# A change to a kernel

A Trainium2 kernel in Tile. Each change is traced through the code before it is run; then its result is given, and at the end why.

## The inputs

From the reference program:

~~~python
D_MODEL = 1024
BATCH = 1
SEQ = 512
DEPTH = 1
DEC_BATCH = 8
DEC_SEQ = 8
PAST_LEN = 4096
PAGE_SIZE = 128
SSM_INNER = D_MODEL
SSM_HEAD_DIM = 64
SSM_HEADS = SSM_INNER // SSM_HEAD_DIM
SSM_GROUPS = 2
SSM_STATE = 128
SSM_CONV = 4
SSM_CHUNK = 64
SSM_CONV_DIM = SSM_INNER + 2 * SSM_GROUPS * SSM_STATE
ML_HEADS = 4
ML_V_DIM = D_MODEL // ML_HEADS
ML_QK_DIM = ML_V_DIM // 2
ML_INNER = ML_HEADS * ML_V_DIM
ML_QK_WIDTH = ML_HEADS * ML_QK_DIM
ML_CHUNK = 64
MIX_WIDTH = SSM_INNER + ML_INNER
IN_WIDTH = SSM_INNER + SSM_CONV_DIM + SSM_HEADS + 2 * ML_QK_WIDTH + ML_INNER + 2 * ML_HEADS + ML_INNER
N_MEM = 256
X_HEADS = 4
X_HEAD_DIM = D_MODEL // X_HEADS
X_WIDTH = X_HEADS * X_HEAD_DIM
FFN_HIDDEN = ((8 * D_MODEL + 3 * 256 - 1) // (3 * 256)) * 256
EPS = 1e-6
kernel_name = 'hymba_ssd_mlstm_memxattn_step'
~~~

The reference program's inputs, by name, type and shape:

~~~text
x_prompt: float32 [1, 512, 1024]
x_sample: float32 [8, 8, 1024]
mem_prompt: float32 [1, 256, 1024]
state_ssm: float32 [1, 8, 16, 64, 128]
state_conv: float32 [1, 8, 3, 1536]
state_mlstm_c: float32 [1, 8, 4, 128, 256]
state_mlstm_n: float32 [1, 8, 4, 128]
state_mlstm_m: float32 [1, 8, 4]
cache_mem_k: float32 [1, 8, 256, 4, 256]
cache_mem_v: float32 [1, 8, 256, 4, 256]
g_pre_mix: float32 [1, 1024]
w_in: float32 [1, 1024, 5656]
conv_w: float32 [1, 4, 1536]
conv_b: float32 [1, 1536]
dt_bias: float32 [1, 16]
a_log: float32 [1, 16]
d_skip: float32 [1, 16]
g_ssm_out: float32 [1, 1024]
b_igate: float32 [1, 4]
b_fgate: float32 [1, 4]
g_mlstm_out: float32 [1, 1024]
w_out: float32 [1, 2048, 1024]
g_post_mix: float32 [1, 1024]
g_mem: float32 [1, 1024]
w_mem_k: float32 [1, 1024, 1024]
w_mem_v: float32 [1, 1024, 1024]
g_pre_x: float32 [1, 1024]
w_xq: float32 [1, 1024, 1024]
w_xo: float32 [1, 1024, 1024]
g_post_x: float32 [1, 1024]
g_pre_ffn: float32 [1, 1024]
w_gate: float32 [1, 1024, 2816]
w_up: float32 [1, 1024, 2816]
w_down: float32 [1, 2816, 1024]
g_post_ffn: float32 [1, 1024]
~~~

## The kernel

This version passes the check below. Parts that the changes do not touch are left out, as marked.

~~~python
from contextlib import ExitStack
import ml_dtypes
import numpy as np
import concourse.bacc as bacc
import concourse.bass as bass
import concourse.tile as tile
from concourse import mybir
from concourse.bass_utils import run_bass_kernel_spmd
F32 = mybir.dt.float32
F32R = mybir.dt.float32r
BF16 = mybir.dt.bfloat16
AF = mybir.ActivationFunctionType
# ... lines 13 to 15 left out
P = 128
T = 576
TP = 512
TS = 64
# ... lines 20 to 51 left out
for _name, _w in [("maskp", 128), ("masks", 64), ("sel", 16)]:
# ... lines 53 to 71 left out
def _const16():
# ... lines 73 to 75 left out
    s["maskp"][:] = np.where(i[:, None] <= i[None, :], 0.0, NEG)
    j = np.arange(TS)
    s["masks"][:TS] = np.where((j[:, None] // 8 == j[None, :] // 8) & (j[:, None] <= j[None, :]), 0.0, NEG)
    for k in (0, 32, 64):
        for h in range(16):
            s["sel"][k + h, h] = 1.0
# ... lines 82 to 93 left out
def build(nc, tc, ctx, I, O):
    V, A, G, S, TE = nc.vector, nc.scalar, nc.gpsimd, nc.sync, nc.tensor
    mm = TE.matmul
# ... lines 97 to 110 left out
    def MP(name="m"):
        return pa.tile([P, 512], F32, name=name, tag="a")
# ... lines 113 to 123 left out
    def C16(k):
        a, b = _c16[k]
        return c16[:, a:b]
# ... lines 127 to 159 left out
        (eng or V).tensor_tensor(lo, src, hi.bitcast(F32), op=ALU.subtract)
        return c
    products = []
    def gemm(ps, units, xh, xl, t0, n, k0=0, k1=None, order=None, late=0):
# ... lines 164 to 182 left out
    def rstd_cols(ssq, chunks, name, d=1024.0, alloc=None):
        nch = len(chunks)
        ps = (alloc or BP)("ps_ss")
        for j in range(nch):
            for i, t_ in enumerate(ssq):
                ssq_mm.append(mm(ps[:, j:j + 1], t_[:, chunks[j][0]:chunks[j][0] + P], ones, start=i == 0,
                                 stop=i == len(ssq) - 1, skip_group_check=True))
# ... lines 190 to 194 left out
    def turned_cols(ssq, chunks, name, d=1024.0, alloc=None):
        nch, nt = len(chunks), min(3, len(chunks))
        ps = (alloc or BP)("ps_ss")
        s = nv.tile([P, nch], F32, name=name + "_s", tag="nt_a", bufs=2)
        for j in range(nt, nch):
            c = 3 * P + j
            ssq_mm.append(mm(ps[:, c:c + 1], ssq[:, chunks[j][0]:chunks[j][0] + P], ones, start=True, stop=True,
                             skip_group_check=True))
# ... lines 203 to 214 left out
        V.tensor_tensor(a, y, y, op=ALU.mult)
        V.scalar_tensor_tensor(a, a, -0.5, v, op0=ALU.mult, op1=ALU.mult)
        rops.append(V.scalar_tensor_tensor(r, a, 1.5, y, op0=ALU.add, op1=ALU.mult))
        return r
    def rstd_rows(rc, chunks, out, alloc=None, copy=None):
        for c0 in range(0, len(chunks), 3):
# ... lines 221 to 224 left out
            for j, (t0, n) in enumerate(part):
                rows.append(TE.transpose(ps[:, t0 - b:t0 - b + n], rc[:n, c0 + j:c0 + j + 1].to_broadcast([n, P]),
# ... lines 227 to 249 left out
    sel = C16("sel")
# ... lines 251 to 266 left out
    psw = MP("ps_warm")
    for _ in range(NWARM):
        mm(psw[:, 0:256], wz[:, 0:128], wz, start=True, stop=True, skip_group_check=True)
# ... lines 270 to 274 left out
    for k in range(KT):
# ... lines 276 to 282 left out
        if k == 0:
            with tc.issue_after(xd.ins), tc.high_priority(offset=300):
                A.activation(sp.tile([P, 1], F32, name="one"), wz[:, 0:1], AF.Exp)
# ... lines 286 to 299 left out
    ps0 = [[GP("ps_in")[:, :n] for _, n in HALVES], [GP("ps_in")[:, :256], MP("ps_in")[:, :320]]]
# ... lines 301 to 315 left out
    ps0.append([MP("ps_in")[:, :n] for _, n in HALVES])
# ... lines 317 to 361 left out
    bcp = stb.enter_context(tc.tile_pool(name="bcp", bufs=1, reuse_waits="tile"))
    bc = bcp.tile([P, 4, T], F32, name="bc")
    cdup = bcp.tile([16, 2, TS], F32, name="cdup")
    cumst = bcp.tile([80, T], BF16, name="cumst")
    ncum = bcp.tile([P, 4, 16], F32, name="ncum")
# ... lines 367 to 374 left out
    A.activation(mcol, PAR("alog"), AF.Exp)
    V.tensor_scalar(mcol, mcol, -1.0, None, op0=ALU.mult)
    def gate_tile():
# ... lines 378 to 382 left out
        for t0, n in HALVES:
            ps = GP("ps_in")[:, :n]
            for k in range(KT):
                mm(ps[0:104, :], h3[:, k, 0:104], U(k, t0, n), start=k == 0, stop=k == KT - 1, skip_group_check=True)
                mm(ps[0:40, :], h3[:, k, 0:40], UL(k, t0, n), start=False, stop=k == KT - 1, skip_group_check=True)
# ... lines 388 to 392 left out
            A.activation(xc, xc, AF.Identity, bias=gb[0:40, :], scale=C32("sgn")[0:40, :])
# ... lines 394 to 399 left out
    def conv_tile(j, dst):
# ... lines 401 to 425 left out
        A.activation(ac[:, 0:600], cb[:, 0:600], AF.Identity, scale=PAR("convw", 4 * j), bias=PAR("convb", j))
# ... lines 427 to 454 left out
    A.activation(e1, e1, AF.Exp, scale=-1.0)
    pl = row("pl", 36)
    V.tensor_scalar(pl, e1, L1P[9], None, op0=ALU.mult)
    for k in range(8, -1, -1):
        V.scalar_tensor_tensor(pl, pl, L1P[k], e1, op0=ALU.add, op1=ALU.mult)
    V.scalar_tensor_tensor(pl, x36, 0.0, pl, op0=ALU.max, op1=ALU.add)
    la = row("la", 36)
    V.tensor_scalar(la, pl, mcol[0:36, :], None, op0=ALU.mult)
    cum = row("cum", 36)
    V.tensor_tensor_scan(cum, rmask, la, 0.0, op0=ALU.mult, op1=ALU.add)
    r4 = slice(32, 36)
    r1 = row("r1", 100)
    with tc.issue_after(pows[0].ins):
        G.memset(r1, 0.0)
    A.copy(r1[0:16, :], cum[0:16, :])
    A.copy(r1[32:48, :], pl[0:16, :])
    i2, mrw, mp = row("i2"), row("mrw", tag="xg"), row("mp", tag="pl")
    l2, gpr = row("l2", tag="e1"), row("gpr", tag="rmask")
    G.tensor_copy(l2[r4, :], la[r4, :])
    G.memset(l2[r4, TP:T:8], NEG)
    G.tensor_copy(i2[r4, :], ig[r4, :])
    m0 = PAR("m0")[r4, :]
    V.tensor_tensor(i2[r4, TP:T:8], la[r4, TP:T:8], m0, op=ALU.add)
    V.tensor_tensor(i2[r4, TP:T:8], i2[r4, TP:T:8], ig[r4, TP:T:8], op=ALU.max)
    V.tensor_tensor_scan(mrw[r4, :], l2[r4, :], i2[r4, :], 0.0, op0=ALU.add, op1=ALU.max)
    G.memset(mp[r4, 0:128], 0.0)
    V.tensor_copy(mp[r4, 128:512].rearrange("p (c t) -> p c t", t=128),
                  mrw[r4, 0:384].rearrange("p (c t) -> p c t", t=128)[:, :, 127:128].to_broadcast([4, 3, 128]))
    V.tensor_copy(mp[r4, 512:576].rearrange("p (c t) -> p c t", t=8), m0.unsqueeze(2).to_broadcast([4, 8, 8]))
    sx = row("sx", tag="la")
    V.tensor_tensor(sx[r4, :], cum[r4, :], mrw[r4, :], op=ALU.subtract)
    sx_done = V.tensor_tensor(sx[r4, :], sx[r4, :], mp[r4, :], op=ALU.add)
    V.tensor_tensor(gpr[r4, :], ig[r4, :], cum[r4, :], op=ALU.subtract)
    V.tensor_tensor(gpr[r4, :], gpr[r4, :], mp[r4, :], op=ALU.subtract)
    r2 = row("r2", 4, tag="i2")
    A.copy(r1[64:68, :], gpr[r4, :])
    A.copy(r1[96:100, :], sx[r4, :])
    A.copy(r2, mrw[r4, :])
    V.tensor_copy(cdup, cum[0:16, TP:T].unsqueeze(1).to_broadcast([16, 2, TS]))
    A.copy(mrow, r2[:, TP:T])
    btt, d1t = row("btt", 48, BF16, tag="ig"), row("d1t", 48, tag="e1")
    for st_, src, n in ((cumst, cum[0:16, :], 16), (sxst, sx[r4, :], 4)):
        b0 = 32 if n == 4 else 0
        bt, d1 = btt[b0:b0 + n, :], d1t[b0:b0 + n, :]
        G.memset(st_, 0.0)
        V.tensor_copy(bt, src)
        A.copy(st_[0:n, :], bt)
        with tc.issue_after(sx_done.ins):
            V.tensor_tensor(d1, src, bt, op=ALU.subtract)
        V.tensor_copy(bt, d1)
        A.copy(st_[32:32 + n, :], bt)
        V.tensor_tensor(d1, d1, bt, op=ALU.subtract)
        A.copy(st_[64:64 + n, :], d1)
    with tc.issue_after(products[140].ins), tc.high_priority(offset=1000):
        psc = MP("ps_ct")
        for c in range(4):
            TE.transpose(psc[:, c * 104:c * 104 + 100], r1[:, c * P:(c + 1) * P], ident[0:100, 0:100])
            TE.transpose(psc[:, c * 104 + 100:c * 104 + 104], r2[:, c * P:(c + 1) * P], ident[0:4, 0:4])
        A.copy(CT[:, 0:4, :], psc[:, 0:416].rearrange("p (c k) -> p c k", c=4))
        psc = MP("ps_ct2")
        TE.transpose(psc[:TS, 0:100], r1[:, TP:T], ident[0:100, 0:100])
        TE.transpose(psc[:TS, 100:104], r2[:, TP:T], ident[0:4, 0:4])
        A.copy(CT[:TS, 4, :], psc[:TS, 0:104])
        pse = MP("ps_en")
        mm(pse[:, 0:416], C32("e127"), CT[:, 0:4, :].rearrange("p c k -> p (c k)"), start=True, stop=True)
        en = pse[:, 0:416].rearrange("p (c k) -> p c k", c=4)
        V.tensor_tensor(wend[:, 0:4, :], en[:, :, 0:16], CT[:, 0:4, 0:16], op=ALU.subtract)
        V.tensor_tensor(wendm[:, 0:4, :], en[:, :, 96:100], CT[:, 0:4, 64:68], op=ALU.add)
        A.activation(decp, en[:, :, 0:16], AF.Exp)
        A.activation(scalem, en[:, :, 96:100], AF.Exp)
        pse = MP("ps_en2")
        mm(pse[:TS, 0:104], C32("esamp")[:TS, :], CT[:TS, 4, :], start=True, stop=True)
        V.tensor_tensor(wend[:TS, 4, :], pse[:TS, 0:16], CT[:TS, 4, 0:16], op=ALU.subtract)
        V.tensor_tensor(wendm[:TS, 4, :], pse[:TS, 96:100], CT[:TS, 4, 64:68], op=ALU.add)
        A.activation(wend[:, 0:4, :], wend[:, 0:4, :], AF.Exp)
        A.activation(wendm[:, 0:4, :], wendm[:, 0:4, :], AF.Exp)
        A.activation(wend[:TS, 4, :], wend[:TS, 4, :], AF.Exp)
        wd = A.activation(wendm[:TS, 4, :], wendm[:TS, 4, :], AF.Exp)
        with tc.issue_after(wd.ins):
            A.activation(expnm, CT[:, 0:4, 100:104], AF.Exp, scale=-1.0)
        V.tensor_scalar(ncum, CT[:, 0:4, 0:16], -1.0, None, op0=ALU.mult)
    S.dma_start(O["mo"][:, 0:1], r2[:, 511:512])
    S.dma_start(O["mo"][:, 1:9], r2[:, 519:576:8])
    stgp.close()
    y = xs
# ... lines 540 to 545 stand in the diff
        ps = MP("ps_bt")
        for c in range(4):
            TE.transpose(ps[:, c * P:(c + 1) * P], Bt[:, c * P:(c + 1) * P], ident)
        btok = sd.tile([P, 4, P], F32, name="btok", tag="btok")
        A.copy(btok, ps.rearrange("p (c k) -> p c k", c=4))
        ps = MP("ps_cb")
        for c in range(4):
# ... lines 553 to 560 stand in the diff
            for j in range(4):
                TE.transpose(ps[:, j * P:(j + 1) * P], xs[:, g * 4 + j, c * P:(c + 1) * P], ident)
            xd = sd.tile([P, 8, 64], F32, name="xdt", tag="xdt", bufs=4)
            V.tensor_tensor(xd, ps.rearrange("p (h k) -> p h k", h=8),
                            CT[:, c, 32 + 8 * g:40 + 8 * g].unsqueeze(2).to_broadcast([P, 8, 64]), op=ALU.mult)
            xdt.append(xd)
            xe = sd.tile([P, 8, 64], F32, name="xe", tag="xe", bufs=1)
            G.tensor_tensor(xe, xd, wend[:, c, 8 * g:8 * g + 8].unsqueeze(2).to_broadcast([P, 8, 64]), op=ALU.mult)
            ps = MP("ps_h")
            states.append(mm(ps, btok[:, c, :], xe.rearrange("p h k -> p (h k)"), start=True, stop=True))
            h = sd.tile([P, 8, 64], F32, name="hs", tag="hs", bufs=4)
            p3 = ps.rearrange("p (h k) -> p h k", h=8)
            if c == 0:
                V.tensor_copy(h, p3)
            else:
                G.tensor_tensor(h, hs[c], decp[:, c, 8 * g:8 * g + 8].unsqueeze(2).to_broadcast([P, 8, 64]), op=ALU.mult)
                V.tensor_tensor(h, h, p3, op=ALU.add)
            hs.append(h)
        S.dma_start(O["ssmp"][:, g * 512:(g + 1) * 512], hs[4].rearrange("p h k -> p (h k)"))
# ... lines 580 to 585 stand in the diff
                psb = MP("ps_l")
# ... lines 587 to 596 stand in the diff
            for c in range(4):
                for k in (1, 0):
# ... lines 599 to 610 stand in the diff
                   Ct[:, c * P:(c + 1) * P], start=True, stop=True, skip_group_check=True)
            V.tensor_tensor(ec, ec, psn[:, 0:384], op=ALU.mult)
            V.scalar_tensor_tensor(y[:, jj, 0:TP], xs[:, jj, 0:TP], PAR("dskip", jj), psi, op0=ALU.mult, op1=ALU.add)
            G.tensor_tensor(y[:, jj, P:TP], y[:, jj, P:TP], ec, op=ALU.add)
    inner, outer, exps, mults = [], [], [], []
    ssd_prompt(0)
    ssd_prompt(1)
    def stacks(pool, a, b, hb, nb=1):
        r, o = slice(32 * hb, 32 * hb + 32), slice(32 - 32 * hb, 64 - 32 * hb)
        l = slice(64, 96)
        sa_ = pool.tile([96, a.shape[-1]], F32R, name="sta", tag="sta", bufs=nb)
        sb_ = pool.tile([96, b.shape[-1]], F32R, name="stb", tag="stb", bufs=nb)
        A.copy(sa_[r, :], a[r, :])
        A.copy(sa_[o, :], a[r, :])
        V.tensor_tensor(sa_[l, :], a[r, :], sa_[r, :].bitcast(F32), op=ALU.subtract)
        A.copy(sb_[r, :], b[r, :])
        V.tensor_tensor(sb_[o, :], b[r, :], sb_[r, :].bitcast(F32), op=ALU.subtract)
        A.copy(sb_[l, :], b[r, :])
        return sa_, sb_
    st2 = ExitStack()
    sd = st2.enter_context(tc.tile_pool(name="ssds", bufs=1, side="right", reuse_waits="tile"))
    vt4_ = SL(2, "vt4", F32, (P, 4608))
    masks8 = C16("masks")[:TS, :].unsqueeze(1).to_broadcast([TS, 8, TS])
    xdts = sd.tile([TS, 16, 64], F32, name="xdts", tag="t4", bufs=4)
    xes = sd.tile([TS, 16, 64], F32, name="xes", tag="t4", bufs=4)
    btk = vt4_[:TS, 4128:4384].rearrange("p (g k) -> p g k", g=2)
    for g in range(2):
        ps = BP("ps_xts")
        with tc.issue_after(states[0].ins):
            for j in range(4):
                TE.transpose(ps[:TS, j * P:(j + 1) * P], xs[:, g * 4 + j, TP:T], ident)
        V.tensor_tensor(xdts[:, 8 * g:8 * g + 8, :], ps[:TS, :].rearrange("p (h k) -> p h k", h=8),
                        CT[:TS, 4, 32 + 8 * g:40 + 8 * g].unsqueeze(2).to_broadcast([TS, 8, 64]), op=ALU.mult)
    ps = BP("ps_bts")
    for g in range(2):
        TE.transpose(ps[:TS, g * P:(g + 1) * P], bc[:, g, TP:T], ident)
    A.copy(btk, ps[:TS, 0:256].rearrange("p (g k) -> p g k", g=2))
    G.tensor_tensor(xes, xdts, wend[:TS, 4, :].unsqueeze(2).to_broadcast([TS, 16, 64]), op=ALU.mult)
    cpad = sd.tile([P, 2, NB, 32], F32, name="cpad")
    G.memset(cpad, 0.0)
    for g in range(2):
        for hb in range(2):
            dst = cpad[:, g, 4 * hb:4 * hb + 4, :].rearrange("p b t -> p (b t)")
            src = bc[:, 2 + g, TP + 32 * hb:TP + 32 * hb + 32]
            for b in range(4):
                G.tensor_copy(dst[:, b * 40:b * 40 + 8], src[:, b * 8:b * 8 + 8])
    decs = vt4_[:, 4384:4512].rearrange("p (h b) -> p h b", h=16)
    psi = BP("ps_yis")
    for g in range(2):
        psb = BP("ps_ls")
        pb3 = psb.rearrange("p (h t) -> p h t", h=8)
        for h in range(8):
            mm(psb[:, h * TS:(h + 1) * TS], sel[:80, 8 * g + h:8 * g + h + 1].to_broadcast([80, P]), cumst[:, TP:T],
               start=h == 0, stop=h == 7, skip_group_check=True)
        A.activation(decs[:, 8 * g:8 * g + 8, :], pb3[:, :, 7:TS:8], AF.Exp)
        lm = sd.tile([TS, 8, TS], F32, name="lms", tag="ts", bufs=1)
        V.tensor_tensor(lm, pb3[:TS], CT[:TS, 4, 8 * g:8 * g + 8].unsqueeze(2).to_broadcast([TS, 8, TS]), op=ALU.subtract)
        G.tensor_tensor(lm, lm, masks8, op=ALU.add)
        A.activation(lm, lm, AF.Exp)
        pcb = BP("ps_cbs")
        mm(pcb[:TS, :TS], bc[:, g, TP:T], bc[:, 2 + g, TP:T], start=True, stop=True)
        V.tensor_tensor(lm, lm, pcb[:TS, :TS].unsqueeze(1).to_broadcast([TS, 8, TS]), op=ALU.mult)
        for h in range(8):
            k, j = h % 2, (8 * g + h) // 2
            mm(psi[64 * k:64 * k + 64, j * TS:(j + 1) * TS], xdts[:, 8 * g + h, :], lm[:, h, :], start=True, stop=True,
               skip_group_check=True)
    yds = sd.tile([P, 8, TS], F32, name="yds", tag="ts", bufs=1)
    G.tensor_tensor(yds, xs[:, :, TP:T], PAR("dskip").unsqueeze(2).to_broadcast([P, 8, TS]), op=ALU.mult)
    V.tensor_tensor(y[:, :, TP:T], yds, psi.rearrange("p (j t) -> p j t", j=8), op=ALU.add)
    ps = BP("ps_eg")
    TE.transpose(ps[:, 0:16], cdup.rearrange("p a t -> p (a t)"), ident[:16, :16])
    ecg = sd.tile([P, 8], F32, name="ecg")
    A.activation(ecg[0:64, :], ps[0:64, 0:8], AF.Exp)
    A.activation(ecg[64:128, :], ps[64:128, 8:16], AF.Exp)
    psh = BP("ps_hs")
    added = []
    hbs = [stacks(sd, btk.rearrange("p g k -> p (g k)"), xes.rearrange("p h k -> p (h k)"), hb, 2) for hb in range(2)]
    for b in range(4):
        hns = [sd.tile([P, 16, 64], F32, name="h0", tag="t4", bufs=4) for _ in range(2)]
        for hb in range(2):
            S.dma_start(hns[hb], I["h0"][4 * hb + b])
        for g in range(2):
            for hb in (1, 0):
                q = 32 * (2 * g + hb)
                mm(psh[q:q + 32, :], cpad[:, g, 4 * hb + b, :],
                   hns[hb][:, 8 * g:8 * g + 8, :].rearrange("p h k -> p (h k)"),
                   start=b == 0, stop=b == 3, skip_group_check=True)
        for hb in range(2):
            bb, hn, (bst, xst) = 4 * hb + b, hns[hb], hbs[hb]
            bm = sd.tile([96, 256], F32R, name="bm", tag="bm", bufs=1)
            A.activation(bm, bst.bitcast(F32), AF.Copy, scale=C32("bmask")[:96, b:b + 1])
            with tc.issue_after(mults[7].ins) if b == 2 else ExitStack():
                G.tensor_tensor(hn, hn, decs[:, :, bb:bb + 1].to_broadcast([P, 16, 64]), op=ALU.mult)
# ... lines 704 to 709 left out
    yin = sd.tile([P, 8, 64], F32, name="yin", tag="ts", bufs=1)
    V.tensor_tensor(yin, psh.rearrange("p (h k) -> p h k", h=8), ecg.unsqueeze(2).to_broadcast([P, 8, 64]), op=ALU.mult)
    ps = BP("ps_yt")
# ... lines 713 to 728 left out
    def gemm_tok(src, xh_, xl_, chunks, evac, cut=CUT, units=None):
        units = units or [split_w(src[:, i, :], cut=cut) for i in range(2)]
        ps = GP("ps_v")
        for c, (t0, n) in enumerate(chunks):
            for k in range(KT):
# ... lines 734 to 737 left out
                mm(o, ah, hi[:, j:j + 256], start=k == 0, stop=False, skip_group_check=True)
                mm(o, al, hi[:, j:j + 256], start=False, stop=False, skip_group_check=True)
                m = mm(o, ah, lo[:, j:j + 256], start=False, stop=k == KT - 1, skip_group_check=True)
        evac(0, ps)
        return m
    def values(g):
# ... lines 744 to 746 left out
        def product(ps, a, b, **kw):
# ... lines 748 to 750 left out
            with tc.issue_after(steps_[-1][1].ins):
                mm(ps, a, b, skip_group_check=True, **kw)
        def products(u, c, first, last):
# ... lines 754 to 770 left out
            if n == TS:
                o = vts[:TS, 2 * g:2 * g + 2, 0:256]
                with tc.issue_after(exps[13].ins) if g else ExitStack():
# ... lines 774 to 802 left out
        V.tensor_tensor(d, d, ex, op=ALU.max)
# ... lines 804 to 807 left out
        V.tensor_tensor(v, d, d, op=ALU.mult)
        V.tensor_tensor(v, v, ss, op=ALU.mult)
        V.tensor_scalar(v, v, 1.0 / 256.0, EPS, op0=ALU.mult, op1=ALU.add)
        G.tensor_tensor(yy, v, C32("nhalf")[:, :n4], op=ALU.pow)
        V.tensor_tensor(a, yy, yy, op=ALU.mult)
        V.scalar_tensor_tensor(a, a, -0.5, v, op0=ALU.mult, op1=ALU.mult)
        V.scalar_tensor_tensor(a, a, 1.5, yy, op0=ALU.add, op1=ALU.mult)
        V.tensor_tensor(a, a, d, op=ALU.mult)
        return a
    for h in range(4):
        q, k = qk[:, h, :], qk[:, 4 + h, :]
        psb = MP("ps_d")
        mm(psb, sel[:68, h:h + 1].to_broadcast([68, P]), sxst[:, 0:TP], start=True, stop=True)
        qs = mp_.tile([P, 384], F32, name="qs", tag="qs", bufs=2)
        A.activation(qs, psb[:, P:TP], AF.Exp)
        G.tensor_tensor(qs, qs, q[:, P:TP], op=ALU.mult)
        dm = mp_.tile([P, 512], F32, name="dm", tag="dm", bufs=2)
        for c in range(4):
            V.scalar_tensor_tensor(dm[:, c * P:(c + 1) * P], psb[:, c * P:(c + 1) * P], CT[:, c, 64 + h:65 + h],
                                   C16("maskp"), op0=ALU.add, op1=ALU.add)
        A.activation(dm, dm, AF.Exp)
        pss = MP("ps_s")
        for c in range(4):
            mm(pss[:, c * P:(c + 1) * P], k[:, c * P:(c + 1) * P], q[:, c * P:(c + 1) * P], start=True, stop=True,
               skip_group_check=True)
        V.tensor_tensor(dm, dm, pss, op=ALU.mult)
        psk = MP("ps_k")
# ... lines 835 to 837 left out
        V.tensor_tensor(kw, psk.rearrange("p (c k) -> p c k", c=4), wendm[:, 0:4, h:h + 1].to_broadcast([P, 4, P]),
                        op=ALU.mult)
        num = mp_.tile([P, 4, 257], F32, name="num", tag="num", bufs=2)
        for c in range(4):
            psn = MP("ps_n")
# ... lines 843 to 846 left out
            psc = MP("ps_c")
# ... lines 848 to 860 left out
        for dv in range(2):
            pst = MP("ps_ht")
# ... lines 863 to 867 left out
    psb = BP("ps_ds")
    pb3 = psb[:, 0:256].rearrange("p (h t) -> p h t", h=4)
    for h in range(4):
        mm(psb[:, h * TS:(h + 1) * TS], sel[:68, h:h + 1].to_broadcast([68, P]), sxst[:, TP:T], start=h == 0, stop=h == 3,
           skip_group_check=True)
    es = vt4_[:, 4128:4384].rearrange("p (h t) -> p h t", h=4)
    A.activation(es, pb3, AF.Exp)
    masks4 = C16("masks")[:TS, :].unsqueeze(1).to_broadcast([TS, 4, TS])
    ds_ = ms.tile([TS, 4, TS], F32, name="ds_")
    V.tensor_tensor(ds_, pb3[:TS], CT[:TS, 4, 64:68].unsqueeze(2).to_broadcast([TS, 4, TS]), op=ALU.add)
    G.tensor_tensor(ds_, ds_, masks4, op=ALU.add)
    A.activation(ds_, ds_, AF.Exp)
    pss = BP("ps_ss")
    for h in range(4):
        mm(pss[:TS, h * TS:(h + 1) * TS], qk[:, 4 + h, TP:T], qk[:, h, TP:T], start=True, stop=True, skip_group_check=True)
# ... lines 883 to 892 left out
    V.tensor_tensor(kws, psk[:TS, :].rearrange("p (h k) -> p h k", h=4),
                    wendm[:TS, 4, :].unsqueeze(2).to_broadcast([TS, 4, P]), op=ALU.mult)
    for hb in range(2):
# ... lines 896 to 898 left out
        for h in range(4):
            mm(psn[32 * h:32 * h + 32, 0:257], ds_[r, h, r], vt[4][r, h, 0:257], start=True, stop=False,
               tile_position=(32 * hb, 32 * h), skip_group_check=True)
        for b in range(4):
# ... lines 903 to 905 left out
            for h in range(4):
                mm(psn[32 * h:32 * h + 32, 0:257], qpad[:, h, bb, :], c0[:, h, 0:257], start=False, stop=b == 3,
                   skip_group_check=True)
# ... lines 909 to 920 left out
        V.tensor_tensor(m4, C32("m4")[:4, :].rearrange("p (h t) -> p h t", h=4),
                        mrow[:, r].unsqueeze(1).to_broadcast([4, 4, 32]), op=ALU.mult)
# ... lines 923 to 925 left out
        A.activation(ex, psx[:, 0:1], AF.Exp, scale=-1.0)
# ... lines 927 to 937 left out
    def z_evac(j):
        def ev(t0, n, ps):
            t = tmp()[:, 0:n]
            with tc.issue_after(mults[15].ins) if t0 and j == 0 else ExitStack():
# ... lines 942 to 949 left out
    split_behind.update({22: (mults[13],), 23: (exps[13], mults[13]), 24: (exps[15], mults[15])})
# ... lines 951 to 1005 left out
    V.tensor_tensor(ogs, ogs, ghalf.unsqueeze(2).to_broadcast([P, KT, TS]), op=ALU.mult)
# ... lines 1007 to 1011 left out
    pn.append(ctx.enter_context(tc.tile_pool(name="pn", bufs=1, space=PSUM, reuse_waits="tile")))
# ... lines 1013 to 1196 left out
    def attn_scores(h, mk):
# ... lines 1198 to 1200 left out
        for tp in range(2):
            pss = MP("ps_at")
            for t2 in range(2):
                t = 2 * tp + t2
                o = pss[:, t2 * 256:(t2 + 1) * 256]
                for kk in range(2):
                    j = 2 * h + kk
                    a_, b_ = qh[:, j, t * P:(t + 1) * P], ql[:, j, t * P:(t + 1) * P]
                    mm(o, a_, mk[:, 0, kk, :], start=kk == 0, stop=False, skip_group_check=True)
                    mm(o, b_, mk[:, 0, kk, :], start=False, stop=False, skip_group_check=True)
                    m = mm(o, a_, mk[:, 1, kk, :], start=False, stop=kk == 1, skip_group_check=True)
            V.reduce_max(mx[:, 2 * tp:2 * tp + 2], pss.rearrange("p (a m) -> p a m", a=2), axis=AX.X)
            V.tensor_tensor(mx[:, 2 * tp:2 * tp + 2], mx[:, 2 * tp:2 * tp + 2], nscol[:, 2 * tp:2 * tp + 2], op=ALU.mult)
            for t2 in range(2):
                t = 2 * tp + t2
                A.activation(pr[:, t, :], pss[:, t2 * 256:(t2 + 1) * 256], AF.Exp, scale=scol[:, t:t + 1],
                             bias=mx[:, t:t + 1], accum_out=sm[:, t:t + 1])
            c2 = slice(2 * tp, 2 * tp + 2)
            V.reciprocal(sm[:, c2], sm[:, c2])
            (V if tp else G).tensor_tensor(pr[:, c2], pr[:, c2], sm[:, c2].unsqueeze(2).to_broadcast([P, 2, 256]),
                                           op=ALU.mult)
        return pr
    def attn_values(h, pr, mv):
        prh = at.tile([P, 2, 512], F32R, name="prh", tag="prh", bufs=1)
        prl = at.tile([P, 2, 512], F32R, name="prl", tag="prl", bufs=1)
        for m in range(2):
            pst = MP("ps_pt")
# ... lines 1228 to 1230 left out
        for dv in range(2):
            j = 2 * h + dv
            pso = MP("ps_ov")
# ... lines 1234 to 1248 left out
    def pick(dst, hb, src, lhs, name):
        for pair in range(2):
            ps = (B0, B1)[pair](name)
            for b2 in range(2):
                b = 2 * pair + b2
                o = ps[:, 256 * b2:256 * b2 + 256]
                for d in range(2):
                    t_ = cached(src[4 * hb + b, :, d])
                    for h in range(4):
                        mm(o[32 * h:32 * h + 32, :], lhs(h, d), t_[:, h, :], start=d == 0, stop=d == 1,
                           skip_group_check=True)
# ... lines 1260 to 1268 left out
    def attn_samples_k(hb):
# ... lines 1270 to 1273 left out
        V.reduce_max(mx, pr, axis=AX.X)
        V.tensor_scalar(mx, mx, -1.0 / 16.0, None, op0=ALU.mult)
        A.activation(pr, pr, AF.Exp, scale=1.0 / 16.0, bias=mx, accum_out=sm)
        V.reciprocal(sm, sm)
        V.tensor_scalar(pr, pr, sm, None, op0=ALU.mult)
# ... lines 1279 to 1293 left out
        V.tensor_tensor(ol4, p4, oh4.bitcast(F32), op=ALU.subtract)
# ... lines 1295 to 1320 left out
    V.tensor_tensor(qsm, qsm, rb2[:, TP:T].unsqueeze(1).to_broadcast([P, 8, TS]), op=ALU.mult)
# ... lines 1322 to 1432 left out
        V.tensor_tensor(a, y, y, op=ALU.mult)
        V.scalar_tensor_tensor(a, a, -0.5, v, op0=ALU.mult, op1=ALU.mult)
        V.scalar_tensor_tensor(r, a, 1.5, y, op0=ALU.add, op1=ALU.mult)
        R[name] = r
    def root_rows(name, i, alloc):
        ps = alloc("ps_rb")
        for c, (t0, n) in enumerate(ECHUNKS[i]):
            b = t0 - EHALVES[i][0]
            TE.transpose(ps[:, b:b + n], R[name][:, c:c + 1].to_broadcast([P, P]), ident)
# ... lines 1442 to 1449 left out
    def resid(i, q):
        o, c = f[:, 2 * q:2 * q + 2, E[i]], x[:, 2 * q:2 * q + 2, E[i]]
        V.tensor_tensor(o, o, rb[:, E[i]].unsqueeze(1).to_broadcast([P, 2, 288]), op=ALU.mult)
        V.tensor_tensor(c, c, o, op=ALU.add)
# ... lines 1454 to 1476 left out
        ps = B[("xo", j), 1]
# ... lines 1478 to 1511 left out
    def half_tile(*ms):
        p, n = ms[0][0], len(ms)
        for k in range(KT):
            for m, (_, u, j, i) in enumerate(ms):
                at_(p + (n * k + m) / 8, product, ("gu"[u], j), ((GP, "g"), (MP, "u"))[u], i, k, u3h, u3l)
# ... lines 1517 to 1540 left out
        V.tensor_tensor(out, a, b, op=ALU.subtract)
# ... lines 1542 to 1552 left out
        V.tensor_tensor(lo, src, hi.bitcast(F32), op=ALU.subtract)
# ... lines 1554 to 1566 left out
    class Seven:
# ... lines 1568 to 1622 left out
        def bank(s):
            return (MP if s.side else GP)("ps_" + s.name)[:, :288]
        def mul(s, ps, w, b, start=True):
            fh, fl = s.factor(w)
            nk = s.n // P
            for k in range(nk):
                wh, wl = fh[:, k, :], fl[:, k, :]
                mm(ps, wh, b[0][k], start=start and k == 0, stop=False, skip_group_check=True)
                mm(ps, wh, b[1][k], start=False, stop=False, skip_group_check=True)
                m = mm(ps, wl, b[0][k], start=False, stop=k == nk - 1, skip_group_check=True)
# ... lines 1633 to 1640 left out
        def done(s, a, i, ps, more=None):
# ... lines 1642 to 1752 left out
    def down_chunk(nk, order, last, w_of, evac, n1):
        ps = {}
        def get(j, i):
            if (j, i) not in ps:
                ps[j, i] = (GP if len(ps) < 3 or len(ps) % 2 else MP)("ps_dn")[:, :HALVES[i][1]]
# ... lines 1758 to 1848 left out
        V.tensor_tensor(fj, fj, ps, op=ALU.add)
        e = add_sq(ph, ssqf, fj, n_, n, t0=t0)
        A.activation(fj, fj, AF.Copy, scale=PAR("g_postffn", j))
# ... lines 1852 to 1857 left out
    def sums(name, terms, chunks, first, last):
        if first:
            tail["ss", name] = B0("ps_ss")
        for m, (t_, b) in enumerate(terms):
            for c, (t0, _) in enumerate(chunks):
                mm(tail["ss", name][:, c:c + 1], t_[:, t0 - b:t0 - b + P], ones, start=first and m == 0 and c == 0,
                   stop=last and m == len(terms) - 1, skip_group_check=True)
# ... lines 1865 to 1880 left out
        V.tensor_tensor(a, y, v, op=ALU.mult)
        V.scalar_tensor_tensor(r, a, -0.5, y, op0=ALU.mult, op1=ALU.mult)
        V.scalar_tensor_tensor(r, r, 1.5, a, op0=ALU.add, op1=ALU.mult)
        tail[name] = r
    def root_rows1():
        tail["ps"] = ps = B0("ps_rb")
        for c, (t0, n) in enumerate(HCHUNKS[1]):
            TE.transpose(ps[:, t0 - 256:t0 - 256 + n], tail["pf1"][:n, c:c + 1].to_broadcast([n, P]), ident[:n, :n])
    def half0(j, k):
        if k == 0:
            tail[j] = (MP if j % 2 else GP)("ps_dn")[:, :256]
# ... lines 1892 to 1906 left out
    def resid1(q):
        o, c = f2[:, 2 * q:2 * q + 2, 256:T], x2[:, 2 * q:2 * q + 2, 256:T]
        V.tensor_tensor(o, o, rb[:, 256:T].unsqueeze(1).to_broadcast([P, 2, 320]), op=ALU.mult)
        V.tensor_tensor(c, c, o, op=ALU.add)
# ... lines 1911 to 1925 left out
    def token_rows(src, i, ps, js=range(4)):
# ... lines 1927 to 1937 left out
    def f_rows(i, js=range(4)):
        if 0 in js:
            tail["ft", i] = (MP if i % 2 else GP)("ps_ft")
# ... lines 1941 to 1943 left out
        V.scalar_tensor_tensor(o, ft[i], rc, o, op0=ALU.mult, op1=ALU.add)
# ... lines 1945 to 1947 left out
        (A if i in (1, 3) else S).dma_start(O["y0"][c, :, 4 * d:4 * d + 4, :], xt[i][0])
# ... lines 1949 to 2066 left out
~~~

## The check

Each version is built for the chip and then run in the instruction-level simulator with its race detector on. The run must end, and the outputs must be finite and agree with the reference within bounds. A version can fail by a data race, a semaphore race, a deadlock, NaN or inf, wrong values, a read of memory that it has not written, or a refusal by the build. The simulator fills memory that was never written with NaN and refuses most reads of bytes that still belong to an earlier tile. Tile gives a tile its slot at its first write; tiles of one tag take their slots in the order in which the code first writes them, while other ready work may be reordered; a deadlock over slots is found when the kernel is built.

## Change 1, to the kernel above

~~~diff
--- before.py
+++ after.py
@@ -540,6 +540,8 @@
     st = ExitStack()
     sd = st.enter_context(tc.tile_pool(name="ssd", bufs=1, reuse_waits="tile"))
     maskp4 = C16("maskp").unsqueeze(1).to_broadcast([P, 4, P])
+    keep = sd.tile([P, P], BF16, name="keep")
+    A.activation(keep, C16("maskp"), AF.Exp)
     states = []
     def ssd_prompt(g):
         Bt, Ct = bc[:, g, :], bc[:, 2 + g, :]
@@ -553,8 +555,9 @@
             m = mm(ps[:, c * P:(c + 1) * P], Bt[:, c * P:(c + 1) * P], Ct[:, c * P:(c + 1) * P], start=True, stop=True,
                    skip_group_check=True)
         outer.append(m)
-        cbs = sd.tile([P, 512], F32, name="cbs", tag="cbs")
-        A.copy(cbs, ps)
+        cbs = sd.tile([P, 4, P], F32, name="cbs", tag="cbs")
+        V.tensor_tensor(cbs, ps.rearrange("p (c k) -> p c k", c=4), keep.unsqueeze(1).to_broadcast([P, 4, P]), op=ALU.mult)
+        cbs = cbs.rearrange("p c k -> p (c k)")
         xdt, hs = [], [None]
         for c in range(4):
             ps = MP("ps_xt")
@@ -580,6 +583,7 @@
         for j in range(4):
             jj = g * 4 + j
             psi = MP("ps_yi")
+            ec = sd.tile([P, 384], F32, name="ec", tag="ec", bufs=1)
             lms = []
             for k in range(2):
                 h = 2 * jj + k
@@ -587,10 +591,10 @@
                 mm(psb, sel[:80, h:h + 1].to_broadcast([80, P]), cumst[:, 0:TP], start=True, stop=True)
                 lm = sd.tile([P, 512], F32, name="lm", tag="tmp", bufs=2)
                 for c in range(4):
-                    V.scalar_tensor_tensor(lm[:, c * P:(c + 1) * P], psb[:, c * P:(c + 1) * P], ncum[:, c, h:h + 1],
-                                           C16("maskp"), op0=ALU.add, op1=ALU.add)
-                exps.append(A.activation(lm, lm, AF.Exp))
-                mults.append(V.tensor_tensor(lm, lm, cbs, op=ALU.mult))
+                    e = A.activation(lm[:, c * P:(c + 1) * P], psb[:, c * P:(c + 1) * P], AF.Exp, bias=ncum[:, c, h:h + 1])
+                exps.append(e)
+                A.activation(ec[64 * k:64 * k + 64, :], psb[64 * k:64 * k + 64, P:TP], AF.Exp)
+                mults.append(V.scalar_tensor_tensor(lm, lm, 1.0, cbs, op0=ALU.min, op1=ALU.mult))
                 lms.append(lm)
                 if len(mults) == 8:
                     G.tensor_copy(sd.tile([P, 1], F32, name="lm0"), lm[:, 0:1])
@@ -599,12 +603,6 @@
                     m = mm(psi[64 * k:64 * k + 64, c * P:(c + 1) * P], xdt[c][:, 2 * j + k, :], lms[k][:, c * P:(c + 1) * P],
                        start=True, stop=True, skip_group_check=True)
             inner.append(m)
-            pse = MP("ps_ec")
-            for k in range(2):
-                mm(pse[64 * k:64 * k + 64, 0:384], sel[:80, 2 * jj + k:2 * jj + k + 1].to_broadcast([80, 64]),
-                   cumst[:, P:TP], start=True, stop=True, skip_group_check=True)
-            ec = sd.tile([P, 384], F32, name="ec", tag="ec", bufs=1)
-            A.activation(ec, pse[:, 0:384], AF.Exp)
             psn = MP("ps_yn")
             for c in range(1, 4):
                 mm(psn[:, (c - 1) * P:c * P], hs[c][:, 2 * j:2 * j + 2, :].rearrange("p h k -> p (h k)"),
~~~

### Trace

1. The hunks, in the diff's order.
- Hunk 1 adds `keep`, a [128,128] BF16 tile in pool "ssd" (256 bytes per partition), written once by a ScalarE Exp of `C16("maskp")`.
- Hunk 2 gives `cbs` the shape [P,4,P] (still 2048 bytes, tag "cbs"). It is filled by a VectorE multiply of the PSUM bank `ps_cb` with `keep`, then viewed as [P,512].
- Hunk 3 moves the `ec` tile() call ahead of the k loop, with tag "ec" and bufs=1.
- Hunk 4 replaces four VectorE mask-adds and one Exp per head with four ScalarE Exps that read PSUM with bias `ncum`. It adds a half-height Exp into `ec` from `psb`, and makes the product `(lm min 1.0) * cbs`.
- Hunk 5 removes `pse` (tag "a"), its two matmuls and its Exp.

2. Is `keep` right and written before use? `s["maskp"]` is 0.0 where row i <= column j, else NEG. Exp gives 1.0 at i <= j. For the rest it gives 0, if NEG is a large negative number; its definition is left out, but the old code relied on it to suppress entries through this same Exp. Both values are exact in BF16. The write stands before `ssd_prompt(0)`, and the reader takes the tile by that name, so Tile records the dependency. `sd` is later rebound to pool "ssds", but `keep` is a separate name and is read only inside the two prompt calls. Both calls run before that rebinding.

3. Is the new `cbs` write legal? Operand 0 is PSUM F32, [128,4,128]; operand 1 is SBUF BF16 with step 0 over c; the output is SBUF F32. That is one PSUM tensor input, within the limit the Trainium skill gives in "PSUM — Partial Sum Buffer". Two-byte SBUF input beside F32 is converted on read. The four matmuls each fill 128 columns, so all 512 PSUM columns are written. For c=0, 1 and 3 the keep column is t - 128c and the row is the key position, the same indexing as the old per-chunk `C16("maskp")`. The rearranged name `cbs` is the one the later product reads, and "c k" merges contiguously.

4. The values in `lm`, by hand. For head h=0, c=0, the old value was exp(psb[s,t] + ncum[s] + mask) * cb. The new one is min(exp(psb[s,t] + ncum[s]), 1) * cb * keep. Where s <= t, `cum` does not rise inside a chunk, because `la` is softplus times a negative `mcol`, so the exponent is at most 0 up to rounding. The clamp changes only rounding above 1 on the diagonal. For c=3, columns 384:512 use `ncum[:, 3, h:h+1]`, as before. For h=15 the slice is 15:16, inside 16. The ScalarE bias is a [128,1] F32 SBUF operand, applied with scale 1.

5. Does anything non-finite follow where s > t? There the exponent is cum[t] - cum[s] >= 0. It grows with the chunk's sum of dt*exp(alog) over as many as 127 tokens. Beyond about 88.7 an F32 Exp becomes inf. The product then takes min(inf, 1.0) = 1.0 before the multiply, and 1.0 * cb * 0 = 0. Without the clamp, inf * 0 would be NaN; with it, no inf reaches `lms` or the matmul. An inf could still stand in `lm` between the Exp and the clamp. Whether it occurs depends on `alog` and the dt bias, whose draw is left out. The outputs stay finite either way; an intermediate inf remains a data-dependent exposure that the printed lines cannot settle.

6. Is `ec` the same value? Old: `pse[64k:64k+64]` = sel column 2jj+k times `cumst[:, P:TP]`, 384 columns. New: `psb` uses sel column h = 2jj+k, broadcast over 128 partitions, with `cumst[:, 0:TP]`. Every partition therefore holds the same row, and `psb[64k:64k+64, P:TP]` is the same 64 x 384 block. k=0 writes partitions 0:64 and k=1 writes 64:128, so `ec` is complete before `V.tensor_tensor(ec, ec, psn[:, 0:384])`. Start partitions 0 and 64 match between input and output.

7. Slots of `ec`. Its first write is now the k=0 Exp of j+1. With bufs=1 that write waits for the `G.tensor_tensor(y..., ec)` of j, a tracked last reader. Does this make a circle? The psb of j+1 is held until that Exp has run. The Exp waits for the GpSimd add of j, which waits for the VectorE product with `psn` of j, which needs a tag "a" slot. In code order `psn`(j) is first written before the `psb` of j+1, so it takes its slot first. The chain points only backward: psb(j+1), ec(j+1), add(j), psn(j), hs and Ct. At j=0 of g=1 the predecessor is j=3 of g=0, with the same direction. At the first trip the slot is free. No circle forms.

8. Tag "a" over one j. Before, the first writes were psb, psb, psi, pse, psn; now psb, psb, psi, psn. Two psb tiles are written before psi, as before, and each is released by ScalarE reads that need no psi. The `lm` tag has bufs=2: lm(j+1,k=0) waits for the psi matmuls of j, issued earlier in the code. Removing `pse` removes only its own write, read and wait; `psn` never read it, and the `ec` dependency moved to the psb Exp.

9. PSUM access collisions. In each head, ScalarE alone reads psb: four Exps and the half-height one, after its matmul. VectorE no longer touches it. `cbs` is read out of `ps_cb` by VectorE in place of ScalarE, after four matmuls. Each is a tracked tile dependency across engines, and two live tiles never share a bank.

10. Lists used later. `exps.append(e)` keeps one ScalarE entry per head, 16 in all, so `exps[13]` and `exps[15]` exist. `mults` keeps one VectorE entry per head, so [7], [13] and [15] exist. The eighth still triggers the `lm0` copy. `inner`, `outer` and `products` keep their counts. Each edge points to an instruction created earlier in the code. `mults[7]` now sits behind ec(j=3) in the code, and both need only work written ahead of the `b == 2` sample multiply.

11. Same-engine neighbours. The in-place `V.scalar_tensor_tensor(lm, lm, 1.0, cbs, ...)` has identical input and output patterns, so elements do not overlap at an offset. The last Exp of `lm` and the product cross ScalarE to VectorE; Tile tracks the tile's accesses, so all four quarter writes are covered, not only `e`. `ec` and `cbs` keep their sizes, and growth is 256 bytes per partition; the total cannot be formed.

12. Weighing. Values, legality, slots and ordering agree with the old computation. The riskiest new access is the unmasked Exp into `lm`, whose possible inf is closed for every consumer by `op0=ALU.min` ahead of the multiply by masked `cbs`. The remaining doubt is that transient inf, with a small one over space. The forecast is a pass.

Verdict before the run: it passes the check (chance of passing: 71 in 100).

### Result

The version produced NaN or inf.

~~~text
NonfiniteError: dt.float32@ps_l_1413_set:[[512, 128], [1, 128]]_acted has 92 nonfinite elements, 0.5615234375%
~~~

## Trying a fix

Step 5 found it. The 92 nonfinite elements, 0.5615234375% of 16384, fill part of one 128 by 128 quarter that the Exp of a `ps_l` tile produced; `_acted` marks that result. The later `min` cannot help: the exponent needs its bound before the Exp.

~~~diff
--- before.py
+++ after.py
@@ -592,6 +592,7 @@
                 lm = sd.tile([P, 512], F32, name="lm", tag="tmp", bufs=2)
                 for c in range(4):
-                    e = A.activation(lm[:, c * P:(c + 1) * P], psb[:, c * P:(c + 1) * P], AF.Exp, bias=ncum[:, c, h:h + 1])
-                exps.append(e)
+                    A.activation(lm[:, c * P:(c + 1) * P], psb[:, c * P:(c + 1) * P], AF.Relu, scale=-1.0,
+                                 bias=CT[:, c, h:h + 1])
+                exps.append(A.activation(lm, lm, AF.Exp, scale=-1.0))
                 A.activation(ec[64 * k:64 * k + 64, :], psb[64 * k:64 * k + 64, P:TP], AF.Exp)
                 mults.append(V.scalar_tensor_tensor(lm, lm, 1.0, cbs, op0=ALU.min, op1=ALU.mult))
~~~

Relu of `CT` minus `psb` is at least 0, so the Exp with scale -1.0 stays at or below 1 up to rounding; `keep` still zeroes the masked half. At s <= t the value is unchanged. `exps` keeps 16 entries and no space is added. `ncum` stays written but unread, like `lm0`. The risks are the first printed use of Relu, the dtype of `CT`, whose declaration is left out, and a hidden later fault; all look small. Chance of passing: 86 in 100.

The patched version passed the check.

The run confirms that bounding the exponent with Relu before the Exp removes the nonfinite values, and that Relu and the `CT` bias build and give values within bounds; it was not run on a chip. For the check, the patch cures the fault. It keeps the exponent on ScalarE, the late mask `keep` and the early `ec`. It gives up the reads of `ncum` and adds one ScalarE instruction per head; `op0=ALU.min` now has little to do. That `CT` is F32 was a guess at a left-out line.

## Why change 1 failed

The rule comes from the check: "NaN or inf" is a failure, and the run shows it applied to an instruction's own intermediate result, not only to the outputs. Before the change, the mask-add with `C16("maskp")` stood ahead of `A.activation(lm, lm, AF.Exp)`, so the entries with row s > column t never reached the Exp as large positive numbers. By the arithmetic, min(inf, 1.0) * (cb * 0) is finite, so a chip's outputs would likely be unharmed (not run).

On a chip. Only the checker objects to this; by the code and the pages no harm to the result on a chip follows (not run).

The trace in hindsight. Step 5 found the place and weighed it too low. It wrote "An inf could still stand in `lm` between the Exp and the clamp", called it data-dependent, and moved on with "The outputs stay finite either way". Step 12 called it closed "for every consumer by `op0=ALU.min`", kept it as a remaining doubt and still forecast a pass, which was false. Both steps weighed the consumers and outputs above the intermediate result, although the check lists "NaN or inf" as a failure in its own right, without limiting it to the outputs.

The printed code gave a warning of the size. A spread of 88.7 over 127 tokens needs an average decay of only about 0.70 per token. `pl` is a softplus, which is 0.693 at input 0, and `la` is that times minus exp(alog), so an exp(alog) slightly above 1 suffices at that input. The input draw is not printed, so this shows risk, not the count of 92. The clamp at 1.0 itself signals that values above 1 were expected.

The patched version keeps the early `ec` Exp from `psb`, the removal of `pse` and the masked `cbs`, and it passes, which bears out the steps on `ec`, slots and list indices.

To carry over. When a causal mask moves from before an Exp to after it, bound the Exp's argument on the masked side wherever it can overflow. A later min protects the consumers but not the Exp's own result, which this check inspects. A later multiply by zero alone does not protect even the consumers, because inf * 0 is NaN.
